# A change to a kernel

A Trainium2 kernel in Tile for eight cores. Each change is traced through the code before it is run; then its result is given, and at the end why.

## The inputs

From the reference program:

~~~python
D_MODEL = 1024
BATCH = 1
SEQ = 1024
DEPTH = 2
N_MIXERS = 2
N_CONV_LAYERS = (DEPTH + 1) // 2
N_ATTN_LAYERS = DEPTH // 2
WIDTH = D_MODEL
N_PROJ = 4
CONV_K = 3
N_DIFF_HEADS = 8
HEAD_DIM = 64
V_DIM = 2 * HEAD_DIM
N_MAPS = 2 * N_DIFF_HEADS
NUM_BUCKETS = 32
MAX_EXACT = NUM_BUCKETS // 2
REL_MAX_DIST = 128
Q_BLOCK = 128
RMS_EPS = 1e-6
kernel_name = "hybrid_shortconv_diffattn_trunk"
_drawn_inputs = setup_float32
def setup_float32(seed: int = 0) -> dict:
    key = jax.random.key(0)
    ks = jax.random.split(key, 13)
    f32 = jnp.float32
    x = jax.random.normal(ks[0], (BATCH, SEQ, D_MODEL), f32)
    norm_g = 1.0 + 0.02 * jax.random.normal(ks[1], (DEPTH, D_MODEL), f32)
    w_in = jax.random.normal(ks[2], (DEPTH, D_MODEL, N_PROJ * WIDTH), f32) * D_MODEL ** -0.5
    w_out = jax.random.normal(ks[3], (DEPTH, WIDTH, D_MODEL), f32) * WIDTH ** -0.5
    conv_w = jax.random.normal(ks[4], (N_CONV_LAYERS, WIDTH, CONV_K), f32) * CONV_K ** -0.5
    lambda_q1 = 0.1 * jax.random.normal(ks[5], (N_ATTN_LAYERS, HEAD_DIM), f32)
    lambda_k1 = 0.1 * jax.random.normal(ks[6], (N_ATTN_LAYERS, HEAD_DIM), f32)
    lambda_q2 = 0.1 * jax.random.normal(ks[7], (N_ATTN_LAYERS, HEAD_DIM), f32)
    lambda_k2 = 0.1 * jax.random.normal(ks[8], (N_ATTN_LAYERS, HEAD_DIM), f32)
    subln_g = 1.0 + 0.02 * jax.random.normal(ks[9], (N_ATTN_LAYERS, V_DIM), f32)
    rel_bias = 0.5 * jax.random.normal(ks[10], (NUM_BUCKETS, N_MAPS), f32)
    final_g = 1.0 + 0.02 * jax.random.normal(ks[11], (D_MODEL,), f32)
    return {"x": x, "norm_g": norm_g, "w_in": w_in, "w_out": w_out, "conv_w": conv_w,
            "lambda_q1": lambda_q1, "lambda_k1": lambda_k1, "lambda_q2": lambda_q2,
            "lambda_k2": lambda_k2, "subln_g": subln_g, "rel_bias": rel_bias,
            "final_g": final_g}
def setup_float32(seed=0):
    import zlib
    import numpy as np
    out = dict(_drawn_inputs(seed))
    spreads = {}
    factors = {'lambda_q1': 64.0,
     'lambda_q2': 3.051,
     'lambda_k2': 4.731,
     'subln_g': 21.768,
     'final_g': 8.003}
    for name, (base, spread) in spreads.items():
        noise = np.random.default_rng([zlib.crc32(name.encode()), seed]).standard_normal(out[name].shape)
        drawn = base * np.exp(spread * noise) if base else spread * noise
        out[name] = __import__('jax').numpy.asarray(drawn.astype(out[name].dtype))
    for name, factor in factors.items():
        out[name] = (out[name] * factor).astype(out[name].dtype)
    return out
def setup_inputs():
    return {k: jnp.asarray(v).astype(jnp.bfloat16) for k, v in setup_float32(0).items()}
~~~

## The kernel

This version passes the check below.

~~~python
import math
import ml_dtypes
import numpy as np
import concourse.bass as bass
from concourse import mybir
A = mybir.AluOpType
AF = mybir.ActivationFunctionType
AX = mybir.AxisListType.X
BF = mybir.dt.bfloat16
F32 = mybir.dt.float32
W8 = ("core_a", "core_b", "hbm")
CHUNKS = ((0, 4), (4, 8))
NT = 8
EPS = 1e-6
LAMBDA_INIT = 0.8 - 0.6 * math.exp(-0.3)
MASK = -1e30
SYNC = mybir.DependencyInfo(mybir.DependencyClass.Sync, mybir.DependencyReason.DATA)
def input_shard_spec():
    return {
        "x": (None, None, W8),
        "conv_w": (None, W8, None),
        "rel_bias": (None, W8),
    }
def _bucket(d):
    d = np.asarray(d, np.int64)
    ds = np.maximum(d, 1).astype(np.float32)
    large = 16 + (np.log(ds / np.float32(16)) / np.float32(math.log(8)) * np.float32(16)).astype(np.int32)
    return np.where(d < 16, d, np.minimum(large, 31))
def _onehots():
    oh = np.zeros((33, 2, 384), np.float32)
    for x in range(383):
        for j, d in ((0, 255 - x), (1, x - 127)):
            if d < 0:
                oh[32, j, x] = 1.0
            else:
                oh[int(_bucket(d)), j, x] += 1.0
                oh[31, j, x] -= 1.0
    return oh.reshape(33, 768)
def kernel(tc, ins, outs):
    nc = tc.nc
    out = outs[0]
    G = [list(range(8))]
    PE, DVE, ACT, POOL, SP = nc.tensor, nc.vector, nc.scalar, nc.gpsimd, nc.sync
    C = len(CHUNKS)
    eye = np.eye(128, dtype=np.float32)
    cst = nc.inline_tensor(np.concatenate([eye, eye[::-1]], 1).astype(ml_dtypes.bfloat16), name="cst")
    ohs = nc.inline_tensor(_onehots().astype(ml_dtypes.bfloat16), name="ohs")
    scr = nc.dram_tensor("bias_scr", [2, 768], BF)
    ET = mybir.EngineType
    with tc.sbuf_pool(name="sb", bufs=1) as sb, tc.sbuf_pool(name="wk", bufs=2) as wk, \
            tc.psum_pool(name="mm", bufs=2) as pmm, tc.psum_pool(name="s", bufs=3) as ps2:
        def mm_tile(name):
            return pmm.tile([128, 512], F32, name=name, tag="mm")
        def pair_tile(name):
            return ps2.tile([128, 1024], F32, name=name, tag="s")
        xs = [sb.tile([128, 4, 128], BF, name=f"xs{c}") for c in range(2)]
        def load_xs(c):
            SP.dma_start(out=xs[c][:], in_=ins["x"][0, c * 512:(c + 1) * 512].rearrange("(t p) d -> p t d", p=128))
        cs = sb.tile([128, 2, 128], BF, name="cs")
        cw = sb.tile([128, 3], BF, name="cw")
        ng = sb.tile([128, 1], BF, name="ng")
        load_xs(0)
        ACT.dma_start(out=cs[:], in_=cst[:].rearrange("p (a b) -> p a b", a=2))
        ident, flip = cs[:, 0], cs[:, 1]
        pid = SP.partition_id()
        wi = [sb.tile([128, 4, 8, 128], BF, name=f"wi{l}") for l in range(2)]
        wo = [sb.tile([128, 8, 1024], BF, name=f"wo{l}") for l in range(2)]
        def load_wi(l, g):
            wv = ins["w_in"][l].rearrange("(k p) (g c) -> p g k c", p=128, g=4)
            return SP.dma_start(out=wi[l][:, g], in_=wv[:, g, :, bass.ds(pid * 128, 128)])
        def load_wo(l, j):
            wv = ins["w_out"][l].rearrange("(r p) d -> p r d", p=128)
            return SP.dma_start(out=wo[l][:, 2 * j:2 * j + 2], in_=wv[:, 2 * j:2 * j + 2])
        def after(ins_, dep):
            tc.add_manual_dep(ins_.ins, dep.ins.name, SYNC, reason="pace the load")
            return ins_
        SP.dma_start(out=ng[:], in_=ins["norm_g"][0, bass.ds(pid * 128, 128)].unsqueeze(1))
        load_xs(1)
        load_wi(0, 1)
        ones = sb.tile([128, 512], BF, name="ones")
        DVE.memset(ones[:], 1.0)
        onesd = sb.tile([8, 1], F32, name="onesd")
        DVE.memset(onesd[:], 1.0 / 1024.0)
        mhalf = sb.tile([128, 8], F32, name="mhalf")
        DVE.memset(mhalf[:], -0.5)
        rb = sb.tile([33, 2], BF, name="rb")
        DVE.memset(rb[32:33, :], MASK)
        v0 = sb.tile([128, 2 + NT * 128], BF, name="v0")
        DVE.memset(v0[:, 0:2], 0.0)
        def shared(name, shape, dt=BF):
            return [sb.tile(shape, dt, name=f"{name}{c}") for c in range(2)]
        xall0 = shared("xall0_", [128, 8, 512])
        pall = shared("pall", [8, 512], F32)
        yall = [shared(f"yall{l}_", [128, 8, 64]) for l in range(2)]
        xres = shared("xres", [128, 8, 64])
        xall1 = shared("xall1_", [128, 8, 512])
        fall = shared("fall", [128, 8, 512])
        allbufs = [t[:] for grp in (xall0, pall, xres, *yall, xall1, fall) for t in grp]
        x1b = shared("x1b", [128, 512])
        qT = sb.tile([128, NT * 128], BF, name="qT")
        kT = sb.tile([128, NT * 128], BF, name="kT")
        szT = sb.tile([128, NT * 128], BF, name="szT")
        va = sb.tile([128, NT, 128], BF, name="va")
        y1 = shared("y1", [128, 512])
        hk = sb.tile([128, 2, 256], BF, name="hk")
        nlam = sb.tile([128, 1], F32, name="nlam")
        with tc.collective(replica_groups=G, shared_outs=allbufs, sems=14) as cc, \
                tc.manual_schedule(engines={ET.PE, ET.DVE, ET.Activation, ET.Pool}):
            sems = iter(cc.sems)
            def allgather(dst, src, rows=False):
                s = next(sems)
                pat = "R p f -> S (R p) f" if rows else "R p f -> S p R f"
                inc = cc.remote_dma_broadcast_einops(dst, src, remote_sem=s, repeat=pat)
                cc.wait_inc(s, inc, acquire=[dst])
            def alltoall(dst, src):
                s = next(sems)
                inc = cc.remote_dma_broadcast_einops(dst, src.rearrange("p (s f) -> p s f", s=8), remote_sem=s,
                                                     rearrange="R P S F -> S P R F")
                cc.wait_inc(s, inc, acquire=[dst])
            def warm(n):
                pw = mm_tile("warm")
                for _ in range(n):
                    PE.matmul(pw[:], lhsT=ones[:, 0:128], rhs=ones[:], start=True, stop=True)
            marks = {}
            def x_stage(c):
                ps = mm_tile("xt")
                for t in range(4):
                    PE.matmul(ps[:, t * 128:(t + 1) * 128], lhsT=xs[c][:, t], rhs=ident, start=True, stop=True)
                if c == 0:
                    DVE.tensor_copy(ngf[:], ng[:])
                xg = wk.tile([128, 512], BF, name="xg")
                marks["xg", c] = DVE.tensor_scalar(out=xg[:], in0=ps[:], scalar1=ngf[:, 0:1], scalar2=None, op0=A.mult)
                sq = wk.tile([128, 512], BF, name="sq")
                ACT.activation(out=sq[:], in_=ps[:], func=AF.Square)
                allgather(xall0[c][:], xg[:])
                xT = wk.tile([128, 512], BF, name="xT")
                return ps, sq, xT
            def x_rows(c, ps_x, sq, xT):
                pr = mm_tile("ssp")
                PE.matmul(pr[0:1, :], lhsT=ones[:, 0:1], rhs=sq[:], start=True, stop=True)
                ssr = wk.tile([1, 512], F32, name="ssr")
                ACT.activation(out=ssr[:], in_=pr[0:1, :], func=AF.Copy)
                allgather(pall[c][:], ssr[:], rows=True)
                ACT.activation(out=xT[:], in_=ps_x[:], func=AF.Copy)
            def norm_scales(c):
                pc = mm_tile("pc")
                for t in range(4):
                    PE.matmul(pc[:, t:t + 1], lhsT=pall[c][:, t * 128:(t + 1) * 128], rhs=onesd[:], start=True, stop=True)
                ms = wk.tile([128, 4], F32, name="ms")
                DVE.tensor_scalar(out=ms[:], in0=pc[:, 0:4], scalar1=EPS, scalar2=None, op0=A.add)
                rc = wk.tile([128, 4], F32, name="rc")
                POOL.tensor_tensor(out=rc[:], in0=ms[:], in1=mhalf[:, 0:4], op=A.pow)
                dg = wk.tile([128, 4, 128], BF, name="dg")
                DVE.tensor_tensor(out=dg[:], in0=ident.unsqueeze(1).to_broadcast([128, 4, 128]),
                                  in1=rc[:].unsqueeze(2).to_broadcast([128, 4, 128]), op=A.mult)
                return dg
            def norm_bcast(dg):
                pr = mm_tile("pr")
                PE.matmul(pr[:], lhsT=ones[:, 0:128], rhs=dg[:].rearrange("p t f -> p (t f)"), start=True, stop=True)
                rb2 = wk.tile([128, 512], BF, name="rbc2")
                ACT.activation(out=rb2[:], in_=pr[:], func=AF.Square)
                rb1 = wk.tile([128, 512], BF, name="rbc")
                ACT.activation(out=rb1[:], in_=pr[:], func=AF.Copy)
                return rb1, rb2
            def gate0(g, c, dst, ks=range(8)):
                for k in ks:
                    m = PE.matmul(dst, lhsT=wi[0][:, g, k], rhs=xall0[c][:, k], start=(k == 0), stop=(k == 7))
                return m
            L0 = [{}, {}]
            def l0_cu(c):
                s = L0[c]
                cu = s["cu"] = pair_tile("cu")
                marks["c", c] = gate0(1, c, cu[:, 0:512])
                marks["u", c] = gate0(2, c, cu[:, 512:1024])
            def l0_z(c):
                s = L0[c]
                zb = s["zb"] = pair_tile("zb")
                dg = norm_scales(c)
                gate0(3, c, zb[:, 0:512], range(0, 4))
                r, r2 = norm_bcast(dg)
                marks["z", c] = gate0(3, c, zb[:, 0:512], range(4, 8))
                cu = s["cu"]
                c1 = wk.tile([128, 512], BF, name="c1")
                DVE.tensor_tensor(out=c1[:], in0=cu[:, 0:512], in1=r2[:], op=A.mult)
                o = 2 + c * 512
                DVE.tensor_tensor(out=v0[:, o:o + 512], in0=cu[:, 512:1024], in1=c1[:], op=A.mult)
                z1 = wk.tile([128, 512], BF, name="z1")
                DVE.tensor_tensor(out=z1[:], in0=zb[:, 0:512], in1=r[:], op=A.mult)
                th = wk.tile([128, 512], BF, name="th")
                ACT.activation(out=th[:], in_=z1[:], func=AF.Tanh, scale=0.5)
                zr = wk.tile([128, 512], BF, name="zr")
                DVE.tensor_tensor(out=zr[:], in0=z1[:], in1=r[:], op=A.mult)
                t1r = s["t1r"] = wk.tile([128, 512], BF, name="t1r")
                DVE.scalar_tensor_tensor(out=t1r[:], in0=th[:], scalar=1.0, in1=zr[:], op0=A.add, op1=A.mult)
            def l0_conv(c):
                s = L0[c]
                cv = mm_tile("cv")
                o = c * 512
                for j in range(3):
                    PE.matmul(cv[:], lhsT=cdiag[:, j], rhs=v0[:, o + j:o + j + 512], start=(j == 0), stop=(j == 2))
                m = s["m"] = wk.tile([128, 512], BF, name="m")
                DVE.tensor_tensor(out=m[:], in0=cv[:], in1=s["t1r"][:], op=A.mult)
            def l0_b(c, ks):
                marks["b", c] = gate0(0, c, L0[c]["zb"][:, 512:1024], ks)
            def l0_y(c):
                s = L0[c]
                y = wk.tile([128, 512], BF, name="y0")
                DVE.tensor_tensor(out=y[:], in0=s["zb"][:, 512:1024], in1=s["m"][:], op=A.mult)
                alltoall(yall[0][c][:], y[:])
            def out_mm(l, c):
                ps = mm_tile("o")
                if l == 0:
                    for j in range(4):
                        for h in range(2):
                            PE.matmul(ps[h * 64:(h + 1) * 64, j * 128:(j + 1) * 128], lhsT=xres[c][:, h * 4 + j], rhs=ident,
                                      start=(j == 0), stop=False)
                else:
                    PE.matmul(ps[:], lhsT=ident, rhs=x1b[c][:], start=True, stop=False)
                for k in range(8):
                    for h in range(2):
                        PE.matmul(ps[h * 64:(h + 1) * 64, :], lhsT=yall[l][c][:, k], rhs=wo[l][:, k, h * 512:(h + 1) * 512],
                                  start=False, stop=(k == 7))
                sq = wk.tile([128, 512], BF, name="osq")
                ss = wk.tile([128, 1], F32, name="oss")
                ACT.activation(out=sq[:], in_=ps[:], func=AF.Square, accum_out=ss[:])
                return ps, ss
            def own_rsqrt(ss):
                pf = mm_tile("pf")
                PE.matmul(pf[:, 0:1], lhsT=fold[:], rhs=ss[:], start=True, stop=True)
                ms = wk.tile([128, 1], F32, name="oms")
                DVE.tensor_scalar(out=ms[:], in0=pf[:, 0:1], scalar1=EPS, scalar2=None, op0=A.add)
                r = wk.tile([128, 1], F32, name="orn")
                POOL.tensor_tensor(out=r[:], in0=ms[:], in1=mhalf[:, 0:1], op=A.pow)
                return r
            def x1_copy(c, ps):
                DVE.tensor_copy(x1b[c][:], ps[:])
            def x1_diag(r):
                dg = wk.tile([128, 128], BF, name="odg")
                DVE.tensor_scalar(out=dg[:], in0=ident, scalar1=r[:, 0:1], scalar2=None, op0=A.mult)
                return dg
            def x1_send(c, dg):
                pt = mm_tile("x1t")
                for j in range(4):
                    PE.matmul(pt[:, j * 128:(j + 1) * 128], lhsT=x1b[c][:, j * 128:(j + 1) * 128], rhs=dg[:], start=True, stop=True)
                xg = wk.tile([128, 8, 64], BF, name="xg1")
                marks["xg1", c] = DVE.tensor_tensor(out=xg[:].rearrange("p (h j) f -> p j h f", h=2),
                                                    in0=pt[:].rearrange("p (j h f) -> p j h f", j=4, h=2),
                                                    in1=g1[:].rearrange("p (h j) -> p j h", h=2).unsqueeze(3).to_broadcast([128, 4, 2, 64]),
                                                    op=A.mult)
                allgather(xall1[c][:], xg[:].rearrange("p k f -> p (k f)"))
            def gate1(g, c, dst, ks=range(8)):
                xv = xall1[c][:].rearrange("p r (k f) -> p r k f", k=8)
                d = dst.rearrange("p (r f) -> p r f", r=8)
                for k in ks:
                    m = PE.matmul(d, lhsT=wi[1][:, g, k], rhs=xv[:, :, k], start=(k == 0), stop=(k == 7))
                return m
            L1 = [{}, {}]
            def q_gate(c, ks):
                if 0 in ks:
                    L1[c]["qk"] = pair_tile("qk")
                gate1(0, c, L1[c]["qk"][:, 0:512], ks)
                if 7 in ks:
                    ACT.activation(out=qT[:, c * 512:(c + 1) * 512], in_=L1[c]["qk"][:, 0:512], func=AF.Copy, scale=0.125)
            def k_gate(c):
                gate1(1, c, L1[c]["qk"][:, 512:1024])
                DVE.tensor_copy(kT[:, c * 512:(c + 1) * 512], L1[c]["qk"][:, 512:1024])
            def v_gate(c):
                pv = L1[c]["vz"] = pair_tile("vz")
                for t in range(4):
                    for k in range(8):
                        for h in range(2):
                            PE.matmul(pv[h * 64:(h + 1) * 64, t * 128:(t + 1) * 128],
                                      lhsT=xall1[c][:, 2 * t + h, k * 64:(k + 1) * 64], rhs=wi[1][:, 2, k],
                                      start=(k == 0), stop=(k == 7))
                ACT.activation(out=va[:, 4 * c:4 * c + 4], in_=pv[:, 0:512].rearrange("p (t f) -> p t f", t=4), func=AF.Copy)
            def z_gate(c):
                pz = L1[c]["vz"][:, 512:1024]
                marks["z1", c] = gate1(3, c, pz)
                th = wk.tile([128, 512], BF, name="th1")
                ACT.activation(out=th[:], in_=pz, func=AF.Tanh, scale=0.5)
                DVE.scalar_tensor_tensor(out=szT[:, c * 512:(c + 1) * 512], in0=th[:], scalar=1.0, in1=pz, op0=A.add, op1=A.mult)
            AT = [{} for _ in range(NT)]
            def S(t):
                s = AT[t]
                kw = (t + 1) * 128
                sp = [pair_tile("sp") for m in range(2)]
                for b0 in range(0, kw, 512):
                    b1 = min(b0 + 512, kw)
                    lo = max(b0, (t - 1) * 128)
                    for m in range(2):
                        p = slice(m * 64, m * 64 + 64)
                        PE.matmul(sp[m][:, b0:b1], lhsT=qT[p, t * 128:(t + 1) * 128], rhs=kT[p, b0:b1], start=True, stop=(lo >= b1))
                    if lo < b1:
                        h0 = lo - (t - 1) * 128
                        for m in range(2):
                            PE.matmul(sp[m][:, lo:b1], lhsT=flip, rhs=hk[:, m, h0:h0 + b1 - lo], start=False, stop=True)
                nm = wk.tile([128, 2], F32, name="nm", bufs=4)
                sm = wk.tile([128, 2], F32, name="sm", bufs=4)
                ps = []
                for m in range(2):
                    DVE.tensor_reduce(out=nm[:, m:m + 1], in_=sp[m][:, :kw], axis=AX, op=A.max, negate=True)
                    p = wk.tile([128, 1024], BF, name=f"p{m}", bufs=3)
                    ACT.activation(out=p[:, :kw], in_=sp[m][:, :kw], func=AF.Exp, bias=nm[:, m:m + 1], accum_out=sm[:, m:m + 1])
                    ps.append(p)
                s["p"], s["sm"] = ps, sm
            def C(t):
                s = AT[t]
                kw = (t + 1) * 128
                rr = s["rr"] = wk.tile([128, 2], F32, name="rr", bufs=4)
                DVE.reciprocal(rr[:], s["sm"][:])
                cf = wk.tile([128, 1], F32, name="cf", bufs=4)
                DVE.scalar_tensor_tensor(out=cf[:], in0=rr[:, 1:2], scalar=nlam[:, 0:1], in1=s["sm"][:, 0:1], op0=A.mult, op1=A.mult)
                p1 = s["p"][1]
                DVE.tensor_scalar(out=p1[:, :kw], in0=p1[:, :kw], scalar1=cf[:, 0:1], scalar2=None, op0=A.mult)
            def T(t):
                s = AT[t]
                p0, p1 = s["p"]
                aT = s["aT"] = wk.tile([128, 1024], BF, name="aT")
                for b in range(0, t + 1, 4):
                    n = min(4, t + 1 - b)
                    pa = mm_tile("pa")
                    for i in range(n):
                        d, sl = pa[:, i * 128:(i + 1) * 128], slice((b + i) * 128, (b + i + 1) * 128)
                        PE.matmul(d, lhsT=p0[:, sl], rhs=ident, start=True, stop=False)
                        PE.matmul(d, lhsT=p1[:, sl], rhs=ident, start=False, stop=True)
                    ACT.activation(out=aT[:, b * 128:(b + n) * 128], in_=pa[:, 0:n * 128], func=AF.Copy)
            def V(t):
                s = AT[t]
                po = mm_tile("po")
                for k in range(t + 1):
                    PE.matmul(po[:, 0:128], lhsT=s["aT"][:, k * 128:(k + 1) * 128], rhs=va[:, k], start=(k == 0), stop=(k == t))
                jk = wk.tile([128, 128], BF, name="jk")
                ss = wk.tile([128, 1], F32, name="ass", bufs=4)
                ACT.activation(out=jk[:], in_=po[:, 0:128], func=AF.Square, scale=s["rr"][:, 0:1], accum_out=ss[:])
                ms = wk.tile([128, 1], F32, name="ams", bufs=4)
                DVE.tensor_scalar(out=ms[:], in0=ss[:], scalar1=1.0 / 128.0, scalar2=EPS, op0=A.mult, op1=A.add)
                rn = wk.tile([128, 1], F32, name="arn", bufs=4)
                POOL.tensor_tensor(out=rn[:], in0=ms[:], in1=mhalf[:, 0:1], op=A.pow)
                ob = s["ob"] = wk.tile([128, 128], BF, name="ob", bufs=4)
                DVE.tensor_scalar(out=ob[:], in0=po[:, 0:128], scalar1=s["rr"][:, 0:1], scalar2=rn[:, 0:1], op0=A.mult, op1=A.mult)
            def F(t):
                pt = pmm.tile([128, 1024], BF, name="ot", tag="mm")
                PE.transpose(pt[:, 0:128], AT[t]["ob"][:], ident)
                c, i = divmod(t, 4)
                DVE.scalar_tensor_tensor(out=y1[c][:, i * 128:(i + 1) * 128], in0=pt[:, 0:128], scalar=sgf[:, 0:1],
                                         in1=szT[:, t * 128:(t + 1) * 128], op0=A.mult, op1=A.mult)
            def finish(c, ps, r):
                fo = wk.tile([128, 512], BF, name="fo")
                DVE.scalar_tensor_tensor(out=fo[:], in0=ps[:], scalar=r[:, 0:1], in1=fgp[:], op0=A.mult, op1=A.mult)
                allgather(fall[c][:], fo[:])
                for h in range(2):
                    eng = SP if h == 0 else ACT
                    eng.dma_start(out=out[0, c * 512:(c + 1) * 512, h * 512:(h + 1) * 512].rearrange("(r p) d -> p r d", r=8),
                                  in_=fall[c][h * 64:(h + 1) * 64])
            ngf = sb.tile([128, 1], F32, name="ngf")
            warm(7)
            xst = [x_stage(0)]
            x_rows(0, *xst[0])
            xst.append(x_stage(1))
            x_rows(1, *xst[1])
            for c in range(2):
                alltoall(xres[c][:], xst[c][2][:])
            after(load_wi(0, 2), marks["xg", 0])
            after(load_wi(0, 3), marks["xg", 0])
            after(load_wi(0, 0), marks["xg", 0])
            SP.dma_start(out=cw[:], in_=ins["conv_w"][0])
            id2 = sb.tile([128, 64], BF, name="id2")
            DVE.tensor_tensor(out=id2[:], in0=ident[:, 0:64], in1=ident[:, 64:128], op=A.add)
            fold = sb.tile([128, 128], F32, name="fold")
            for h in range(2):
                DVE.tensor_scalar(out=fold[:, h * 64:(h + 1) * 64], in0=id2[:], scalar1=1.0 / 1024.0, scalar2=None, op0=A.mult)
            cdiag = sb.tile([128, 3, 128], BF, name="cdiag")
            cwf = sb.tile([128, 3], F32, name="cwf")
            DVE.tensor_scalar(out=cwf[:], in0=cw[:], scalar1=0.5, scalar2=None, op0=A.mult)
            for j in range(3):
                DVE.tensor_scalar(out=cdiag[:, j], in0=ident, scalar1=cwf[:, j:j + 1], scalar2=None, op0=A.mult)
            warm(14)
            l0_cu(0)
            l0_z(0)
            for j in range(4):
                after(load_wo(0, j), marks["c", 0])
            l0_conv(0)
            l0_b(0, range(8))
            l0_y(0)
            oh = sb.tile([33, 768], BF, name="oh")
            lam4 = sb.tile([128, 4, 64], BF, name="lam4")
            sg = sb.tile([128, 1], BF, name="sg")
            fgp = sb.tile([128, 512], BF, name="fgp")
            g8 = sb.tile([8, 128], BF, name="g8")
            after(SP.dma_start(out=g8[:], in_=ins["norm_g"][1].rearrange("(k p) -> k p", k=8)), marks["z", 0])
            SP.dma_start(out=oh[:], in_=ohs[:])
            SP.dma_start(out=rb[0:32, :], in_=ins["rel_bias"][:, :])
            SP.dma_start(out=sg[:], in_=ins["subln_g"].rearrange("o d -> d o"))
            for i, n in enumerate(("lambda_q1", "lambda_k1", "lambda_q2", "lambda_k2")):
                SP.dma_start(out=lam4[:, i], in_=ins[n][:, :].to_broadcast([128, 64]))
            for h in range(2):
                SP.dma_start(out=fgp[h * 64:(h + 1) * 64], in_=ins["final_g"][h * 512:(h + 1) * 512].unsqueeze(0).to_broadcast([64, 512]))
            l0_cu(1)
            l0_z(1)
            for g in (0, 1):
                after(load_wi(1, g), marks["u", 1])
            o0 = out_mm(0, 0)
            x1_copy(0, o0[0])
            l0_conv(1)
            l0_b(1, range(0, 4))
            r = own_rsqrt(o0[1])
            l0_b(1, range(4, 8))
            l0_y(1)
            dg = x1_diag(r)
            pg = mm_tile("pg")
            PE.matmul(pg[:, 0:8], lhsT=g8[:], rhs=ident[0:8, 0:8], start=True, stop=True)
            g1 = sb.tile([128, 8], F32, name="g1")
            DVE.tensor_copy(g1[:], pg[:, 0:8])
            x1_send(0, dg)
            for g in (2, 3):
                after(load_wi(1, g), marks["xg1", 0])
            pb = mm_tile("pb")
            gs = wk.tile([2, 384], BF, name="gs")
            PE.matmul(pb[0:2, 0:384], lhsT=rb[:], rhs=oh[:, 0:384], start=True, stop=True)
            DVE.tensor_copy(gs[:], pb[0:2, 0:384])
            SP.dma_start(out=scr[:, 0:384], in_=gs[:])
            for m in range(2):
                SP.dma_start(out=hk[:, m], in_=bass.AP(tensor=scr, offset=m * 768, ap=[[1, 128], [1, 256]]))
            pr = wk.tile([128, 2, 64], F32, name="lpr")
            DVE.tensor_tensor(out=pr[:], in0=lam4[:, 0:4:2], in1=lam4[:, 1:4:2], op=A.mult)
            ls = wk.tile([128, 2], F32, name="ls")
            DVE.reduce_sum(out=ls[:], in_=pr[:], axis=AX)
            le = wk.tile([128, 2], F32, name="le")
            ACT.activation(out=le[:], in_=ls[:], func=AF.Exp)
            DVE.scalar_tensor_tensor(out=nlam[:], in0=le[:, 1:2], scalar=-LAMBDA_INIT, in1=le[:, 0:1], op0=A.add, op1=A.subtract)
            sgf = sb.tile([128, 1], F32, name="sgf")
            DVE.tensor_scalar(out=sgf[:], in0=sg[:], scalar1=0.5 * (1.0 - LAMBDA_INIT), scalar2=None, op0=A.mult)
            o0 = out_mm(0, 1)
            x1_copy(1, o0[0])
            q_gate(0, range(0, 4))
            r = own_rsqrt(o0[1])
            dg = x1_diag(r)
            q_gate(0, range(4, 8))
            k_gate(0)
            x1_send(1, dg)
            for j in range(4):
                after(load_wo(1, j), marks["xg1", 1])
            S(0)
            v_gate(0)
            S(1)
            C(0)
            z_gate(0)
            T(0)
            S(2)
            C(1)
            V(0)
            T(1)
            S(3)
            C(2)
            F(0)
            V(1)
            T(2)
            q_gate(1, range(8))
            C(3)
            F(1)
            V(2)
            T(3)
            k_gate(1)
            S(7)
            F(2)
            V(3)
            v_gate(1)
            S(6)
            F(3)
            alltoall(yall[1][0][:], y1[0][:])
            C(7)
            z_gate(1)
            T(7)
            S(5)
            C(6)
            V(7)
            T(6)
            F(7)
            o1 = out_mm(1, 0)
            r = own_rsqrt(o1[1])
            S(4)
            C(5)
            V(6)
            finish(0, o1[0], r)
            T(5)
            C(4)
            F(6)
            V(5)
            T(4)
            F(5)
            V(4)
            F(4)
            alltoall(yall[1][1][:], y1[1][:])
            o1 = out_mm(1, 1)
            r = own_rsqrt(o1[1])
            finish(1, o1[0], r)
~~~

## The check

Each version is built for the chip and then run in the instruction-level simulator with its race detector on. The run must end, and the outputs must be finite and agree with the reference within bounds. A version can fail by a data race, a semaphore race, a deadlock, NaN or inf, wrong values, a read of memory that it has not written, or a refusal by the build. The simulator fills memory that was never written with NaN and refuses most reads of bytes that still belong to an earlier tile. Tile gives a tile its slot at its first write; tiles of one tag take their slots in the order in which the code first writes them, while other ready work may be reordered; a deadlock over slots is found when the kernel is built.

## Change 1, to the kernel above

~~~diff
--- before.py
+++ after.py
@@ -76,7 +76,7 @@
             return ins_
         SP.dma_start(out=ng[:], in_=ins["norm_g"][0, bass.ds(pid * 128, 128)].unsqueeze(1))
         load_xs(1)
-        load_wi(0, 1)
+        load_wi(0, 3)
         ones = sb.tile([128, 512], BF, name="ones")
         DVE.memset(ones[:], 1.0)
         onesd = sb.tile([8, 1], F32, name="onesd")
@@ -117,13 +117,13 @@
                 inc = cc.remote_dma_broadcast_einops(dst, src.rearrange("p (s f) -> p s f", s=8), remote_sem=s,
                                                      rearrange="R P S F -> S P R F")
                 cc.wait_inc(s, inc, acquire=[dst])
-            def warm(n):
-                pw = mm_tile("warm")
+            def warm(dst, n):
                 for _ in range(n):
-                    PE.matmul(pw[:], lhsT=ones[:, 0:128], rhs=ones[:], start=True, stop=True)
+                    PE.matmul(dst, lhsT=ones[:, 0:128], rhs=ones[:, 0:dst.free_size()], start=True, stop=True)
             marks = {}
-            def x_stage(c):
+            def x_stage(c, fill):
                 ps = mm_tile("xt")
+                warm(ps[:], fill)
                 for t in range(4):
                     PE.matmul(ps[:, t * 128:(t + 1) * 128], lhsT=xs[c][:, t], rhs=ident, start=True, stop=True)
                 if c == 0:
@@ -132,16 +132,18 @@
                 marks["xg", c] = DVE.tensor_scalar(out=xg[:], in0=ps[:], scalar1=ngf[:, 0:1], scalar2=None, op0=A.mult)
                 sq = wk.tile([128, 512], BF, name="sq")
                 ACT.activation(out=sq[:], in_=ps[:], func=AF.Square)
-                allgather(xall0[c][:], xg[:])
-                xT = wk.tile([128, 512], BF, name="xT")
-                return ps, sq, xT
-            def x_rows(c, ps_x, sq, xT):
+                return ps, sq, xg
+            def x_rows(c, sq, fill):
                 pr = mm_tile("ssp")
+                warm(pr[:], fill)
                 PE.matmul(pr[0:1, :], lhsT=ones[:, 0:1], rhs=sq[:], start=True, stop=True)
                 ssr = wk.tile([1, 512], F32, name="ssr")
-                ACT.activation(out=ssr[:], in_=pr[0:1, :], func=AF.Copy)
-                allgather(pall[c][:], ssr[:], rows=True)
-                ACT.activation(out=xT[:], in_=ps_x[:], func=AF.Copy)
+                marks["row", c] = ACT.activation(out=ssr[:], in_=pr[0:1, :], func=AF.Copy)
+                return ssr
+            def x_keep(c, ps):
+                xT = wk.tile([128, 512], BF, name="xT")
+                ACT.activation(out=xT[:], in_=ps[:], func=AF.Copy)
+                return xT
             def norm_scales(c):
                 pc = mm_tile("pc")
                 for t in range(4):
@@ -157,37 +159,38 @@
             def norm_bcast(dg):
                 pr = mm_tile("pr")
                 PE.matmul(pr[:], lhsT=ones[:, 0:128], rhs=dg[:].rearrange("p t f -> p (t f)"), start=True, stop=True)
+                rb1 = wk.tile([128, 512], BF, name="rbc")
+                ACT.activation(out=rb1[:], in_=pr[:], func=AF.Copy)
                 rb2 = wk.tile([128, 512], BF, name="rbc2")
                 ACT.activation(out=rb2[:], in_=pr[:], func=AF.Square)
-                rb1 = wk.tile([128, 512], BF, name="rbc")
-                ACT.activation(out=rb1[:], in_=pr[:], func=AF.Copy)
                 return rb1, rb2
             def gate0(g, c, dst, ks=range(8)):
                 for k in ks:
                     m = PE.matmul(dst, lhsT=wi[0][:, g, k], rhs=xall0[c][:, k], start=(k == 0), stop=(k == 7))
                 return m
             L0 = [{}, {}]
+            def l0_z(c, fill=0):
+                s = L0[c]
+                s["zc"] = pair_tile("zc")
+                warm(s["zc"][:, 0:512], fill)
+                marks["z", c] = gate0(3, c, s["zc"][:, 0:512])
+                s["dg"] = norm_scales(c)
             def l0_cu(c):
                 s = L0[c]
-                cu = s["cu"] = pair_tile("cu")
-                marks["c", c] = gate0(1, c, cu[:, 0:512])
-                marks["u", c] = gate0(2, c, cu[:, 512:1024])
-            def l0_z(c):
-                s = L0[c]
-                zb = s["zb"] = pair_tile("zb")
-                dg = norm_scales(c)
-                gate0(3, c, zb[:, 0:512], range(0, 4))
-                r, r2 = norm_bcast(dg)
-                marks["z", c] = gate0(3, c, zb[:, 0:512], range(4, 8))
-                cu = s["cu"]
-                c1 = wk.tile([128, 512], BF, name="c1")
-                DVE.tensor_tensor(out=c1[:], in0=cu[:, 0:512], in1=r2[:], op=A.mult)
-                o = 2 + c * 512
-                DVE.tensor_tensor(out=v0[:, o:o + 512], in0=cu[:, 512:1024], in1=c1[:], op=A.mult)
+                zc = s["zc"]
+                ub = s["ub"] = pair_tile("ub")
+                marks["c", c] = gate0(1, c, zc[:, 512:1024])
+                gate0(2, c, ub[:, 0:512], range(0, 4))
+                r, r2 = norm_bcast(s["dg"])
                 z1 = wk.tile([128, 512], BF, name="z1")
-                DVE.tensor_tensor(out=z1[:], in0=zb[:, 0:512], in1=r[:], op=A.mult)
+                DVE.tensor_tensor(out=z1[:], in0=zc[:, 0:512], in1=r[:], op=A.mult)
                 th = wk.tile([128, 512], BF, name="th")
                 ACT.activation(out=th[:], in_=z1[:], func=AF.Tanh, scale=0.5)
+                c1 = wk.tile([128, 512], BF, name="c1")
+                DVE.tensor_tensor(out=c1[:], in0=zc[:, 512:1024], in1=r2[:], op=A.mult)
+                marks["u", c] = gate0(2, c, ub[:, 0:512], range(4, 8))
+                o = 2 + c * 512
+                DVE.tensor_tensor(out=v0[:, o:o + 512], in0=ub[:, 0:512], in1=c1[:], op=A.mult)
                 zr = wk.tile([128, 512], BF, name="zr")
                 DVE.tensor_tensor(out=zr[:], in0=z1[:], in1=r[:], op=A.mult)
                 t1r = s["t1r"] = wk.tile([128, 512], BF, name="t1r")
@@ -201,14 +204,15 @@
                 m = s["m"] = wk.tile([128, 512], BF, name="m")
                 DVE.tensor_tensor(out=m[:], in0=cv[:], in1=s["t1r"][:], op=A.mult)
             def l0_b(c, ks):
-                marks["b", c] = gate0(0, c, L0[c]["zb"][:, 512:1024], ks)
+                marks["b", c] = gate0(0, c, L0[c]["ub"][:, 512:1024], ks)
             def l0_y(c):
                 s = L0[c]
                 y = wk.tile([128, 512], BF, name="y0")
-                DVE.tensor_tensor(out=y[:], in0=s["zb"][:, 512:1024], in1=s["m"][:], op=A.mult)
+                DVE.tensor_tensor(out=y[:], in0=s["ub"][:, 512:1024], in1=s["m"][:], op=A.mult)
                 alltoall(yall[0][c][:], y[:])
-            def out_mm(l, c):
+            def out_mm(l, c, fill=0):
                 ps = mm_tile("o")
+                warm(ps[:], fill)
                 if l == 0:
                     for j in range(4):
                         for h in range(2):
@@ -257,15 +261,16 @@
             L1 = [{}, {}]
             def q_gate(c, ks):
                 if 0 in ks:
-                    L1[c]["qk"] = pair_tile("qk")
-                gate1(0, c, L1[c]["qk"][:, 0:512], ks)
+                    L1[c]["q"] = mm_tile("q")
+                gate1(0, c, L1[c]["q"][:], ks)
                 if 7 in ks:
-                    ACT.activation(out=qT[:, c * 512:(c + 1) * 512], in_=L1[c]["qk"][:, 0:512], func=AF.Copy, scale=0.125)
+                    ACT.activation(out=qT[:, c * 512:(c + 1) * 512], in_=L1[c]["q"][:], func=AF.Copy, scale=0.125)
             def k_gate(c):
-                gate1(1, c, L1[c]["qk"][:, 512:1024])
-                DVE.tensor_copy(kT[:, c * 512:(c + 1) * 512], L1[c]["qk"][:, 512:1024])
+                pk = mm_tile("k")
+                gate1(1, c, pk[:])
+                DVE.tensor_copy(kT[:, c * 512:(c + 1) * 512], pk[:])
             def v_gate(c):
-                pv = L1[c]["vz"] = pair_tile("vz")
+                pv = mm_tile("v")
                 for t in range(4):
                     for k in range(8):
                         for h in range(2):
@@ -274,11 +279,11 @@
                                       start=(k == 0), stop=(k == 7))
                 ACT.activation(out=va[:, 4 * c:4 * c + 4], in_=pv[:, 0:512].rearrange("p (t f) -> p t f", t=4), func=AF.Copy)
             def z_gate(c):
-                pz = L1[c]["vz"][:, 512:1024]
-                marks["z1", c] = gate1(3, c, pz)
+                pz = mm_tile("z")
+                gate1(3, c, pz[:])
                 th = wk.tile([128, 512], BF, name="th1")
-                ACT.activation(out=th[:], in_=pz, func=AF.Tanh, scale=0.5)
-                DVE.scalar_tensor_tensor(out=szT[:, c * 512:(c + 1) * 512], in0=th[:], scalar=1.0, in1=pz, op0=A.add, op1=A.mult)
+                ACT.activation(out=th[:], in_=pz[:], func=AF.Tanh, scale=0.5)
+                DVE.scalar_tensor_tensor(out=szT[:, c * 512:(c + 1) * 512], in0=th[:], scalar=1.0, in1=pz[:], op0=A.add, op1=A.mult)
             AT = [{} for _ in range(NT)]
             def S(t):
                 s = AT[t]
@@ -294,15 +299,17 @@
                         h0 = lo - (t - 1) * 128
                         for m in range(2):
                             PE.matmul(sp[m][:, lo:b1], lhsT=flip, rhs=hk[:, m, h0:h0 + b1 - lo], start=False, stop=True)
-                nm = wk.tile([128, 2], F32, name="nm", bufs=4)
-                sm = wk.tile([128, 2], F32, name="sm", bufs=4)
-                ps = []
-                for m in range(2):
-                    DVE.tensor_reduce(out=nm[:, m:m + 1], in_=sp[m][:, :kw], axis=AX, op=A.max, negate=True)
-                    p = wk.tile([128, 1024], BF, name=f"p{m}", bufs=3)
-                    ACT.activation(out=p[:, :kw], in_=sp[m][:, :kw], func=AF.Exp, bias=nm[:, m:m + 1], accum_out=sm[:, m:m + 1])
-                    ps.append(p)
-                s["p"], s["sm"] = ps, sm
+                s["sp"] = sp
+                s["nm"] = wk.tile([128, 2], F32, name="nm", bufs=4)
+                s["sm"] = wk.tile([128, 2], F32, name="sm", bufs=4)
+                s["p"] = [None, None]
+            def M(t, m):
+                s = AT[t]
+                kw = (t + 1) * 128
+                nm = s["nm"][:, m:m + 1]
+                DVE.tensor_reduce(out=nm, in_=s["sp"][m][:, :kw], axis=AX, op=A.max, negate=True)
+                p = s["p"][m] = wk.tile([128, 1024], BF, name=f"p{m}", bufs=3)
+                ACT.activation(out=p[:, :kw], in_=s["sp"][m][:, :kw], func=AF.Exp, bias=nm, accum_out=s["sm"][:, m:m + 1])
             def C(t):
                 s = AT[t]
                 kw = (t + 1) * 128
@@ -332,12 +339,18 @@
                 jk = wk.tile([128, 128], BF, name="jk")
                 ss = wk.tile([128, 1], F32, name="ass", bufs=4)
                 ACT.activation(out=jk[:], in_=po[:, 0:128], func=AF.Square, scale=s["rr"][:, 0:1], accum_out=ss[:])
+                s["ss"], s["po"] = ss, po
+            def N(t):
+                s = AT[t]
                 ms = wk.tile([128, 1], F32, name="ams", bufs=4)
-                DVE.tensor_scalar(out=ms[:], in0=ss[:], scalar1=1.0 / 128.0, scalar2=EPS, op0=A.mult, op1=A.add)
+                DVE.tensor_scalar(out=ms[:], in0=s["ss"][:], scalar1=1.0 / 128.0, scalar2=EPS, op0=A.mult, op1=A.add)
                 rn = wk.tile([128, 1], F32, name="arn", bufs=4)
                 POOL.tensor_tensor(out=rn[:], in0=ms[:], in1=mhalf[:, 0:1], op=A.pow)
+                s["rn"] = rn
+            def O(t):
+                s = AT[t]
                 ob = s["ob"] = wk.tile([128, 128], BF, name="ob", bufs=4)
-                DVE.tensor_scalar(out=ob[:], in0=po[:, 0:128], scalar1=s["rr"][:, 0:1], scalar2=rn[:, 0:1], op0=A.mult, op1=A.mult)
+                DVE.tensor_scalar(out=ob[:], in0=s["po"][:, 0:128], scalar1=s["rr"][:, 0:1], scalar2=s["rn"][:, 0:1], op0=A.mult, op1=A.mult)
             def F(t):
                 pt = pmm.tile([128, 1024], BF, name="ot", tag="mm")
                 PE.transpose(pt[:, 0:128], AT[t]["ob"][:], ident)
@@ -349,45 +362,49 @@
                 DVE.scalar_tensor_tensor(out=fo[:], in0=ps[:], scalar=r[:, 0:1], in1=fgp[:], op0=A.mult, op1=A.mult)
                 allgather(fall[c][:], fo[:])
                 for h in range(2):
-                    eng = SP if h == 0 else ACT
-                    eng.dma_start(out=out[0, c * 512:(c + 1) * 512, h * 512:(h + 1) * 512].rearrange("(r p) d -> p r d", r=8),
+                    SP.dma_start(out=out[0, c * 512:(c + 1) * 512, h * 512:(h + 1) * 512].rearrange("(r p) d -> p r d", r=8),
                                   in_=fall[c][h * 64:(h + 1) * 64])
             ngf = sb.tile([128, 1], F32, name="ngf")
-            warm(7)
-            xst = [x_stage(0)]
-            x_rows(0, *xst[0])
-            xst.append(x_stage(1))
-            x_rows(1, *xst[1])
-            for c in range(2):
-                alltoall(xres[c][:], xst[c][2][:])
-            after(load_wi(0, 2), marks["xg", 0])
-            after(load_wi(0, 3), marks["xg", 0])
-            after(load_wi(0, 0), marks["xg", 0])
-            SP.dma_start(out=cw[:], in_=ins["conv_w"][0])
+            psA, sqA, xgA = x_stage(0, 7)
+            allgather(xall0[0][:], xgA[:])
+            after(load_wi(0, 1), marks["xg", 0])
+            rowA = x_rows(0, sqA, 2)
+            allgather(pall[0][:], rowA[:], rows=True)
+            after(load_wi(0, 2), marks["row", 0])
+            after(load_wi(0, 0), marks["row", 0])
+            psB, sqB, xgB = x_stage(1, 1)
+            allgather(xall0[1][:], xgB[:])
+            xTA = x_keep(0, psA)
+            rowB = x_rows(1, sqB, 3)
+            allgather(pall[1][:], rowB[:], rows=True)
+            xTB = x_keep(1, psB)
+            alltoall(xres[0][:], xTA[:])
+            alltoall(xres[1][:], xTB[:])
+            after(SP.dma_start(out=cw[:], in_=ins["conv_w"][0]), marks["row", 1])
+            for j in range(4):
+                after(load_wo(0, j), marks["row", 1])
+            fold = sb.tile([128, 128], F32, name="fold")
             id2 = sb.tile([128, 64], BF, name="id2")
             DVE.tensor_tensor(out=id2[:], in0=ident[:, 0:64], in1=ident[:, 64:128], op=A.add)
-            fold = sb.tile([128, 128], F32, name="fold")
             for h in range(2):
                 DVE.tensor_scalar(out=fold[:, h * 64:(h + 1) * 64], in0=id2[:], scalar1=1.0 / 1024.0, scalar2=None, op0=A.mult)
+            l0_z(0, 2)
             cdiag = sb.tile([128, 3, 128], BF, name="cdiag")
             cwf = sb.tile([128, 3], F32, name="cwf")
+            l0_cu(0)
             DVE.tensor_scalar(out=cwf[:], in0=cw[:], scalar1=0.5, scalar2=None, op0=A.mult)
             for j in range(3):
                 DVE.tensor_scalar(out=cdiag[:, j], in0=ident, scalar1=cwf[:, j:j + 1], scalar2=None, op0=A.mult)
-            warm(14)
-            l0_cu(0)
-            l0_z(0)
-            for j in range(4):
-                after(load_wo(0, j), marks["c", 0])
+            l0_b(0, range(0, 6))
             l0_conv(0)
-            l0_b(0, range(8))
+            l0_b(0, range(6, 8))
             l0_y(0)
             oh = sb.tile([33, 768], BF, name="oh")
             lam4 = sb.tile([128, 4, 64], BF, name="lam4")
             sg = sb.tile([128, 1], BF, name="sg")
             fgp = sb.tile([128, 512], BF, name="fgp")
             g8 = sb.tile([8, 128], BF, name="g8")
-            after(SP.dma_start(out=g8[:], in_=ins["norm_g"][1].rearrange("(k p) -> k p", k=8)), marks["z", 0])
+            SP.dma_start(out=g8[:], in_=ins["norm_g"][1].rearrange("(k p) -> k p", k=8))
             SP.dma_start(out=oh[:], in_=ohs[:])
             SP.dma_start(out=rb[0:32, :], in_=ins["rel_bias"][:, :])
             SP.dma_start(out=sg[:], in_=ins["subln_g"].rearrange("o d -> d o"))
@@ -395,10 +412,10 @@
                 SP.dma_start(out=lam4[:, i], in_=ins[n][:, :].to_broadcast([128, 64]))
             for h in range(2):
                 SP.dma_start(out=fgp[h * 64:(h + 1) * 64], in_=ins["final_g"][h * 512:(h + 1) * 512].unsqueeze(0).to_broadcast([64, 512]))
+            for g in (0, 1):
+                after(load_wi(1, g), marks["z", 1] if ("z", 1) in marks else marks["b", 0])
+            l0_z(1)
             l0_cu(1)
-            l0_z(1)
-            for g in (0, 1):
-                after(load_wi(1, g), marks["u", 1])
             o0 = out_mm(0, 0)
             x1_copy(0, o0[0])
             l0_conv(1)
@@ -430,67 +447,60 @@
             DVE.scalar_tensor_tensor(out=nlam[:], in0=le[:, 1:2], scalar=-LAMBDA_INIT, in1=le[:, 0:1], op0=A.add, op1=A.subtract)
             sgf = sb.tile([128, 1], F32, name="sgf")
             DVE.tensor_scalar(out=sgf[:], in0=sg[:], scalar1=0.5 * (1.0 - LAMBDA_INIT), scalar2=None, op0=A.mult)
-            o0 = out_mm(0, 1)
+            o0 = out_mm(0, 1, 4)
             x1_copy(1, o0[0])
             q_gate(0, range(0, 4))
             r = own_rsqrt(o0[1])
             dg = x1_diag(r)
             q_gate(0, range(4, 8))
-            k_gate(0)
             x1_send(1, dg)
             for j in range(4):
                 after(load_wo(1, j), marks["xg1", 1])
-            S(0)
+            k_gate(0)
             v_gate(0)
-            S(1)
-            C(0)
+            S(0); M(0, 0); M(0, 1)
             z_gate(0)
-            T(0)
-            S(2)
-            C(1)
-            V(0)
-            T(1)
-            S(3)
-            C(2)
-            F(0)
-            V(1)
-            T(2)
-            q_gate(1, range(8))
-            C(3)
-            F(1)
-            V(2)
-            T(3)
-            k_gate(1)
-            S(7)
-            F(2)
-            V(3)
-            v_gate(1)
-            S(6)
-            F(3)
+            def step(n, t, f, mid=(), after_T=(), end=()):
+                if n is not None:
+                    S(n)
+                    M(n, 0)
+                if t is not None:
+                    C(t)
+                if f is not None:
+                    N(f)
+                for x in mid:
+                    x()
+                if t is not None:
+                    T(t)
+                for x in after_T:
+                    x()
+                if n is not None:
+                    M(n, 1)
+                if f is not None:
+                    O(f)
+                    F(f)
+                if t is not None:
+                    V(t)
+                for x in end:
+                    x()
+            step(1, 0, None)
+            step(2, 1, 0)
+            step(3, 2, 1, end=[lambda: q_gate(1, range(8)), lambda: k_gate(1)])
+            step(7, 3, 2, mid=[lambda: v_gate(1)])
+            step(6, 7, 3, mid=[lambda: z_gate(1)], after_T=[])
             alltoall(yall[1][0][:], y1[0][:])
-            C(7)
-            z_gate(1)
-            T(7)
-            S(5)
-            C(6)
-            V(7)
-            T(6)
-            F(7)
-            o1 = out_mm(1, 0)
-            r = own_rsqrt(o1[1])
-            S(4)
-            C(5)
-            V(6)
-            finish(0, o1[0], r)
-            T(5)
-            C(4)
-            F(6)
-            V(5)
-            T(4)
-            F(5)
-            V(4)
-            F(4)
+            step(5, 6, 7)
+            fin = {}
+            def o1_start(c, fill=0):
+                fin[c] = out_mm(1, c, fill)
+            def o1_norm(c):
+                fin[c] = fin[c][0], own_rsqrt(fin[c][1])
+            step(4, 5, 6, after_T=[lambda: o1_start(0)])
+            o1_norm(0)
+            step(None, 4, 5)
+            finish(0, *fin[0])
+            N(4); O(4); F(4)
             alltoall(yall[1][1][:], y1[1][:])
-            o1 = out_mm(1, 1)
-            r = own_rsqrt(o1[1])
-            finish(1, o1[0], r)
+            o1_start(1, 8)
+            o1_norm(1)
+            finish(1, *fin[1])
~~~

### Trace

1. The hunks, in order.
 - The first early weight load becomes `load_wi(0, 3)`.
 - `warm(dst, n)` writes into a given PSUM tile and no longer has its own `mm` tile.
 - `x_stage`, `x_rows` and the new `x_keep` split the work on x. The allgathers move to the main sequence, and `xt` lives until `x_keep`.
 - `norm_bcast` swaps its two ACT copies.
 - `l0_z` and `l0_cu` regroup the gates into pair tiles `zc` (z, c) and `ub` (u, b).
 - `out_mm` takes a fill.
 - `q`, `k`, `v`, `z` move from tag `s` to tag `mm`.
 - `S` loses its softmax to `M(t, m)`. `V` is split into `V`, `N`, `O`, so `po` lives until `O`.
 - `finish` issues both stores from SP.
 - The main sequence is rewritten with `step(n, t, f, ...)`, `o1_start` and `o1_norm`.

2. PSUM space. Tag `mm` has `bufs=2` tiles of [128,512] F32, one bank each. Tag `s` has 3 tiles of two banks each. That makes 2 + 6 = 8 banks, unchanged. The `ot` tile, [128,1024] BF, is 2 KiB and also one bank. No more `mm` slots exist than two.

3. Are slots rotated or taken from a free pool? The earlier version wrote `o`, then `pf`, then `po` of `V(6)` before `finish(0)` read `o`. Under rotation `po` would have needed the slot of `o`, so the order only works if `po` takes the slot freed by `pf`. The counts below use the free pool, the more lenient rule.

4. Start-up. `xt0` takes one slot and `ssp0` the other. `xt1` needs `rowA` to free `ssp0`. `ssp1` needs `xTA` to free `xt0`, and ACT runs sqA, rowA, sqB, xTA, rowB, xTB. No earlier ACT entry needs `ssp1`, so `ssp1` gets its slot. `pc` then takes whichever of `ssp1` and `xt1` is freed. Start-up drains.

5. Does the filler corrupt the tiles it writes? Each filler matmul has `start=True, stop=True`, and the real group follows in program order on PE with `start` set. As the Trainium skill's PSUM page states, `first_mm` clears the bits of the bank over the written quadrants and overwrites. In `out_mm(0, ...)` the start at `j == 0` clears the bits for each half, so j = 1..3 overwrite the filler. The values survive. In `ssp` only row 0 is read.

6. Layer 0 pairs. `zc0`, `ub0` and `zc1` fill the three `s` slots, and `ub1` takes the slot of `zc0` after `z1` and `c1` read it. z and c occupy separate banks of `zc`, and u and b separate banks of `ub`. `l0_y` reads `ub[:, 512:1024]`, which `l0_b` wrote. The names agree.

7. Marks and semaphores. `marks["z", 1]` is not yet set where it is tested, so the conditional picks `marks["b", 0]`, set by `l0_b(0, range(6, 8))`. The collectives number 2 + 2 + 2 (x, rows, xres), 2 + 2 (layer outputs), 2 (xall1) and 2 (fall), 14 for `sems=14`.

8. Layer 1 entry on `mm`. `o` is released by `x1_copy` and Square, both before `pf`. The live tiles at `pf` are `q` and a freed `o`, so `pf` fits. `x1t` follows `pf`. `k`, `v` and `z` each have their reads issued directly after them. This stretch is open-ended nowhere.

9. Attention pairs. In `step(n, ...)` `S(n)` writes two `s` tiles. The previous `M(n, 1)` ran in the preceding step, so at least two are free. `p0` and `p1` have 3 buffers with two live. `C(t)` reads `sm` whose two columns were written by `M(t, 0)` and `M(t, 1)` one step before.

10. Attention on `mm`, middle trip `step(7, 3, 2, mid=v_gate(1))`. On entry `po2` is held, since `O(2)` comes later in the step. `v` uses the other slot and is freed by the ACT copy to `va`. `pa` of `T(3)` uses it next. `O(2)` frees `po2`, and then `ot` and `po3` fit. On exit only `po3` is held. `step(6, 7, 3)` with `z_gate(1)` does the same: DVE reaches `szT` before anything that depends on `T(7)`.

11. Last trips: `step(4, 5, 6, after_T=[lambda: o1_start(0)])`. On entry `po6` is held. `T(5)` passes two `pa` tiles through the other slot. `o1_start(0)` then writes `o` there, and `o` stays until `finish(0, *fin[0])`. `O(6)` frees `po6`; `ot` of `F(6)` takes that slot and DVE frees it; `V(5)` writes `po5` there. On exit both `mm` slots are held, by `o` and `po5`.

12. The next line is `o1_norm(0)`, which calls `own_rsqrt`: `pf = mm_tile("pf")` and a PE matmul into it. It needs a third slot. `o` is freed only by `finish(0, ...)`, whose scalar `r` comes from `pf`. `po5` is freed only by `O(5)`, in the following `step(None, 4, 5)`.

13. Can `O(5)` run first? Its operands are `po5`, `rr` and `rn` from `N(5)`, none of which needs `pf`. However, DVE is named in `manual_schedule(engines={ET.PE, ET.DVE, ET.Activation, ET.Pool})`, which is taken to keep those engines in written order. On DVE the order is `oms` reading `pf[:, 0:1]`, then `C(4)`, `N(5)`, `O(5)`. The cycle is: `pf` waits for `O(5)` to free a slot, `O(5)` sits behind `oms` on DVE, and `oms` waits for `pf`. The previous version had no such hold, because `V` contained the `ob` read.

14. Remainder. After `o1_start(1, 8)` no `po` is held, since `O(4)` and `F(4)` precede it, so that tail is free of the hold. The moved SP stores read `fall` after its wait.

15. Forecast. No wrong value, unordered access or unwritten read was found. The single fault met is the slot cycle among `o`, `po5` and `pf` in a two-slot tag. It arises on every schedule that keeps DVE in written order, and should be found when the kernel is built. The remaining doubt is whether the manual schedule lets `O(5)` move ahead of `oms`, and whether `dst.free_size()` is accepted, which the lines do not show.

Verdict before the run: it deadlocks (chance of passing: 6 in 100).

### Result

The version deadlocked.

~~~text
concourse.bass_interp.DeadlockException: Deadlock detected!
Tile pf_1100 (needed by I-1101, InstMatmult from kernel.py::233) is waiting for a slot of tag 'mm' of pool 'mm' (bufs=2); all of that tag's slots are held by o_1061, po_1090.
If the tiles on a line above must be live at the same time, raise bufs= for their tag or give some of them another tag.
Core 0, ins I-1103, InstTensorScalarPtr from kernel.py::235 deadlocked waiting for instruction I-1101, InstMatmult from kernel.py::233 to complete in instruction I-1103
Core 0, ins I-1105, InstTensorTensor from kernel.py::237 deadlocked waiting for instruction I-1103, InstTensorScalarPtr from kernel.py::235 to complete in instruction I-1105
Core 0, ins I-1107, InstReciprocal from kernel.py::317 deadlocked waiting for instruction I-1103, InstTensorScalarPtr from kernel.py::235 to start in instruction I-1107
Core 0, ins I-1109, InstTensorScalarPtr from kernel.py::319 deadlocked waiting for instruction I-1107, InstReciprocal from kernel.py::317 to complete in instruction I-1109
Core 0, ins I-1110, InstTensorScalarPtr from kernel.py::321 deadlocked waiting for instruction I-1109, InstTensorScalarPtr from kernel.py::319 to complete in instruction I-1110
Core 0, ins I-1112, InstTensorScalarPtr from kernel.py::346 deadlocked waiting for instruction I-1110, InstTensorScalarPtr from kernel.py::321 to start in instruction I-1112
Core 0, ins I-1114, InstTensorTensor from kernel.py::348 deadlocked waiting for instruction I-1112, InstTensorScalarPtr from kernel.py::346 to complete in instruction I-1114
Core 0, ins I-1114, InstTensorTensor from kernel.py::348 deadlocked waiting for instruction I-1105, InstTensorTensor from kernel.py::237 to start in instruction I-1114
Core 0, ins I-1117, InstMatmult from kernel.py::331 deadlocked waiting for instruction I-1101, InstMatmult from kernel.py::233 to start in instruction I-1117
Core 0, ins I-1118, InstMatmult from concourse/k
~~~

## Trying a fix

Steps 11 to 13 found it: pf_1100 waits behind o_1061 and po_1090 (`po5`), and I-1103, `oms`, precedes I-1112, `O(5)`. `T(4)` would meet the same two holders. Running `N(5)` and `O(5)` before `o1_norm(0)` frees `po5` for both places.

~~~diff
--- before.py
+++ after.py
@@ -497,6 +497,8 @@
                 fin[c] = fin[c][0], own_rsqrt(fin[c][1])
             step(4, 5, 6, after_T=[lambda: o1_start(0)])
+            N(5)
+            O(5)
             o1_norm(0)
-            step(None, 4, 5)
+            step(None, 4, None, after_T=[lambda: F(5)])
             finish(0, *fin[0])
             N(4); O(4); F(4)
~~~

`O(5)` needs nothing from `pf`, so `po5` is released first. Beside `o`, the other slot then serves `pf`, two `pa` tiles, `ot` and `po4` in turn; `finish(0)` frees `o` before `o1_start(1, 8)`. `ob` has four buffers, so holding it until `F(5)` is safe. All of `y1[1]` is still written before its alltoall. The remaining risk is a race or a value fault that the build failure hid. Chance of passing: 88 in 100.

The patched version passed the check.

The pass confirms that with `O(5)` ahead of `pf` both that tile and the `pa` tiles of `T(4)` get slots; the patched version was not run on a chip. `T(4)` alone would not have stuck: its `pa` tiles would wait for `O(5)`, and nothing that `O(5)` needs stands behind them on DVE, ACT or Pool. The patch cures the fault. It gives up the split for tile 5: DVE now runs `N(5)` and `O(5)`, with the Pool step between them, before `oms` and `C(4)`. The paragraph before the run misnames I-1112: it is the `ams` instruction of `N(5)`, two lines above the Pool `pow`, I-1114. `O(5)` follows it in written order and does not appear in the printed part of the message. Another place, not run, is `o1_norm(0)` after `O(6)` and before `V(5)`, with `finish(0, ...)` before `T(4)`; ahead of `O(6)`, `pf` would find `o` and `po6` holding both slots.

## Why change 1 failed

A tile keeps its slot until its last reader is done, and the engines named in `manual_schedule` keep written order; the second rule comes from that call and the waits printed in the message. Before the change `V` ended with its own read of `po`, and `own_rsqrt` followed `out_mm(1, 0)` at once. `finish(0, ...)` also stood before `T(5)`, so `o` was never held beside an unread `po` while another `mm` tile was due.

On a chip. The build stops while the instructions are being ordered, so no program exists and nothing reaches a chip.

The trace in hindsight. The forecast was right, and steps 11 and 12 decided it. Step 13 took written order on DVE from `manual_schedule` as an assumption; the message bears it out, with I-1107 waiting for I-1103 "to start". The free-pool reading in step 3 was an inference from the passing kernel. The doubt on `dst.free_size()` is settled: the build got past it, and the patched version passes with it. The trace stopped at `pf` and did not count the `pa` tiles of `T(4)`, which come before `O(5)` in `step(None, 4, 5)`.

To carry over. When a tile's last read is moved to a later stage of a software pipeline, count the live tiles of its tag at each tile written in between, and check whether the freeing read sits behind that new tile's reader on an in-order engine.
